# A change to a kernel

A Trainium2 kernel in raw Bass. Each change is traced through the code before it is run; then its result is given, and at the end why.

## The inputs

From the reference program:

~~~python
D_MODEL = 1024
BATCH = 1
SEQ = 512
DEPTH = 2
N_EVEN = (DEPTH + 1) // 2
N_ODD = DEPTH // 2
ALPHA = (2.0 * DEPTH) ** 0.25
BETA = (8.0 * DEPTH) ** -0.25
LN_EPS = 1e-5
NEG_INF = -1e30
D_S5 = D_MODEL // 2
S5_GROUP = 16
S5_GROUPS = D_S5 // S5_GROUP
S5_STATE = 64
DT_MIN = 0.001
DT_MAX = 0.1
D_CONV = D_MODEL // 2
CONV_WIDTH = 31
EVEN_IN = D_S5 + 2 * D_CONV
HEAD_DIM = 64
N_HEADS = D_MODEL // HEAD_DIM
N_KV_HEADS = 4
GQA = N_HEADS // N_KV_HEADS
CMP_LEN = 32
CMP_STRIDE = 16
SEL_LEN = 64
N_SELECT = 16
WINDOW = 512
Q_BLOCK = 64
FORCE_BONUS = 1e4
ROPE_THETA = 10000.0
Q_WIDTH = N_HEADS * HEAD_DIM
KV_WIDTH = N_KV_HEADS * HEAD_DIM
GATE_WIDTH = 3 * N_HEADS
ODD_IN = Q_WIDTH + 6 * KV_WIDTH + GATE_WIDTH
N_EXPERTS = 64
TOP_K = 8
D_EXPERT = D_MODEL // 4
D_SHARED = D_MODEL // 4
ROUTE_SCALE = 2.5
EXPERT_BLOCK = 128
kernel_name = "s5_conformer_nsa_moe_hybrid"
~~~

The reference program's inputs, by name, type and shape:

~~~text
x: float32 [1, 512, 1024]
ev_w_in: float32 [1, 1024, 1536]
ev_b_in: float32 [1, 1536]
s5_lam_re: float32 [1, 32, 64]
s5_lam_im: float32 [1, 32, 64]
s5_log_dt: float32 [1, 32]
s5_b_re: float32 [1, 32, 64, 16]
s5_b_im: float32 [1, 32, 64, 16]
s5_c_re: float32 [1, 32, 16, 64]
s5_c_im: float32 [1, 32, 16, 64]
s5_d: float32 [1, 32, 16]
s5_w_glu: float32 [1, 512, 512]
s5_b_glu: float32 [1, 512]
cv_w: float32 [1, 31, 512]
cv_b: float32 [1, 512]
cv_ln_g: float32 [1, 512]
cv_ln_b: float32 [1, 512]
ev_w_out: float32 [1, 1024, 1024]
od_w_in: float32 [1, 1024, 2608]
cmp_w_k: float32 [1, 32, 64, 64]
cmp_w_v: float32 [1, 32, 64, 64]
cmp_pe_k: float32 [1, 32, 64]
cmp_pe_v: float32 [1, 32, 64]
od_w_out: float32 [1, 1024, 1024]
ln1_g: float32 [2, 1024]
ln1_b: float32 [2, 1024]
ln2_g: float32 [2, 1024]
ln2_b: float32 [2, 1024]
router_w: float32 [2, 1024, 64]
router_b: float32 [2, 64]
ex_w_gate: float32 [2, 64, 1024, 256]
ex_w_up: float32 [2, 64, 1024, 256]
ex_w_down: float32 [2, 64, 256, 1024]
sh_w_gate: float32 [2, 1024, 256]
sh_w_up: float32 [2, 1024, 256]
sh_w_down: float32 [2, 256, 1024]
~~~

## The kernel

This version passes the check below. Parts that the changes do not touch are left out, as marked.

~~~python
from contextlib import ExitStack
import numpy as np
from concourse import mybir
from concourse.bass import IndirectOffsetOnAxis, ds
BF16 = mybir.dt.bfloat16
F32, F32R, U32, I32 = mybir.dt.float32, mybir.dt.float32r, mybir.dt.uint32, mybir.dt.int32
ALU, ACT, AX = mybir.AluOpType, mybir.ActivationFunctionType, mybir.AxisListType
class Names:
    pass
P = 128
SEQ, D, NT = 512, 1024, 4
KC = D // P
E, TOPK, DE = 64, 8, 256
HC = DE // P
ALPHA, EPS, ROUTE_SCALE = 4.0 ** 0.25, 1e-5, 2.5
HP = P // 2
STEPS, SLOTS = 3, 4
MIN_ROUNDS, MAX_ROUNDS = SEQ * TOPK // P // SLOTS, 31
# ... lines 19 to 21 left out
class Part:
    def __init__(self, nc, name):
        self.nc, self.name, self.stack, self.sems = nc, name, ExitStack(), []
    def __enter__(self):
        return self
    def __exit__(self, *exc):
        done = self.stack.__exit__(*exc)
        if exc[0] is None and self.sems:
            self.nc.clear_and_free_semaphores(self.sems)
            self.nc.all_engine_barrier()
        return done
    def sb(self, name, shape, dtype=F32):
        return self.stack.enter_context(self.nc.sbuf_tensor(f"{self.name}_{name}", shape, dtype))
    def ps(self, name, shape, dtype=F32):
        return self.stack.enter_context(self.nc.psum_tensor(f"{self.name}_{name}", shape, dtype))
    def sem(self, name):
        self.sems.append(self.nc.alloc_semaphore(f"{self.name}_{name}"))
        return self.sems[-1]
class Chain:
    def __init__(self, sem):
        self.sem, self.count = sem, 0
    def mark(self, instruction):
        instruction.then_inc(self.sem, 1)
        self.count += 1
        return self.count
    def link(self, engine, instruction):
        engine.wait_ge(self.sem, self.mark(instruction))
def emit_transposes(pe, x_sb, ident, banks, done, evacuated):
    for c in range(KC):
        if c >= 2:
            pe.wait_ge(evacuated[c % 2], c // 2)
        for i in range(NT):
            mm = pe.transpose(banks[c % 2][:, i * P:(i + 1) * P],
                              x_sb[:, i, :].rearrange("t (k c) -> t c k", c=KC)[:, c, :], ident)
        mm.then_inc(done, 1)
# ... lines 57 to 63 stand in the diff
        owner_id = s.sb("owner_id", [1, NBT], I32)
        last_round = s.sb("last_round", [E, 1], I32)
        per_slot = 2 * KC * DE + HC * D
        weights = s.sb("weights", [P, (SLOTS - 1) * per_slot])
        wide = g.wide[:].rearrange("p k d -> p (k d)")
        spaces = [weights[:, j * per_slot:(j + 1) * per_slot] for j in range(SLOTS - 1)] + [wide[:, 0:per_slot]]
# ... lines 70 to 88 left out
        scores, biased, rest, sel, gate, pos = [early[:, q * NT * E:(q + 1) * NT * E].rearrange("p (i e) -> p i e", i=NT) for q in range(6)]
        posT, selT, gateT = [early[0:E, 6 * NT * E + q * SEQ:6 * NT * E + (q + 1) * SEQ] for q in range(3)]
        flat_xgT = xgT[:].rearrange("p k t -> p (k t)")
        rw = flat_xgT[:, 0:KC * E].rearrange("p (c e) -> p c e", c=KC)
        gleft = flat_xgT[:, KC * E:KC * E + NT * NBT].rearrange("p (i b) -> p i b", i=NT)
        rb = s.sb("rb", [P, E])
        top = s.sb("top", [P, NT, 8])
# ... lines 96 to 103 left out
        large, small, spilt = s.sb("large", [E, NBT]), s.sb("small", [E, NBT]), s.sb("spilt", [E, NBT])
        owner, ownbase, below = s.sb("owner", [E, NBT]), s.sb("ownbase", [E, NBT]), s.sb("below", [E, NBT])
# ... lines 106 to 113 stand in the diff
        nchunk_ready, incl_done, owner_ready = s.sem("nchunk_ready"), s.sem("incl_done"), s.sem("owner_ready")
        ids_done, below_ready, rank_done = s.sem("ids_done"), s.sem("below_ready"), s.sem("rank_done")
# ... lines 116 to 131 left out
        half_done, folded, summed, stored = s.sem("half_done"), s.sem("folded"), s.sem("summed"), s.sem("stored")
        adds = Chain(s.sem("adds"))
        dve_steps = Chain(s.sem("dve_steps"))
        block = s.stack.enter_context(nc.Block())
        def load_gu(sp, e, j):
            for k, src in enumerate((w["ex_w_gate"], w["ex_w_up"])):
                sp.dma_start(wgu[j][:, k], src[layer, ds(e, 1)].rearrange("o (p c) f -> p (o c) f", c=KC)).then_inc(gu_landed[j], 16)
        def load_dn(sp, e, j):
            sp.dma_start(wdn[j][:, :, :], w["ex_w_down"][layer, ds(e, 1)].rearrange("o (p c) n -> p (o c) n", c=HC)).then_inc(dn_landed[j], 16)
        def rounds(eng):
            eng.wait_ge(owners, 2)
            last = eng.value_load(last_round[0:1, 0:1], min_val=MIN_ROUNDS - 1, max_val=MAX_ROUNDS - 1)
# ... lines 144 to 156 left out
            return k == STEPS - 1 and not (type(t) is int and t < 0)
        def later(t, k, n):
# ... lines 159 to 172 stand in the diff
                load_gu(sp, e, j)
# ... lines 174 to 217 left out
            if out is None:
                sp.wait_ge(summed, 1)
                g.load_wide(sp, w["od_w_in_heads"].rearrange("(p c) f -> p c f", c=KC)[:, :, 0:D])
            else:
                for i in range(NT):
                    norm.wait_tile(sp, i)
# ... lines 224 to 226 left out
        def _(pool):
# ... lines 228 to 261 left out
            for t, last in rounds(pool):
                for k in range(STEPS):
                    if not last:
                        gather_next(t, k)
# ... lines 266 to 280 stand in the diff
                for k in range(a, b):
                    mm = pe.matmul(bG[:, :], g.xT[:, k, i * P:(i + 1) * P], sgu[:, :, k, :],
                                   start=(k == 0), stop=(k == KC - 1))
                if b == KC:
                    mm.then_inc(sh_gu_done, 1)
# ... lines 286 to 354 left out
            def down(t, k):
# ... lines 356 to 366 left out
                for half in range(2):
                    cols = slice(half * 512, (half + 1) * 512)
                    for n in range(HC):
                        if not paired(t, k):
                            mm = pe.matmul(bY[half][:, :], hidT[:, n, :], wdn[j][:, n, cols], start=(n == 0), stop=(n == HC - 1))
                        else:
                            for h in range(2):
# ... lines 374 to 382 stand in the diff
                    pe.matmul(bS[:, i * E:(i + 1) * E], c["ones"], sel[:, j, :], start=False, stop=(j == i - 1))
# ... lines 384 to 394 stand in the diff
                pe.transpose(bX[0][0:E, i * P:(i + 1) * P], pos[:, i, :], c["ident"])
                mm = pe.transpose(bX[1][0:E, i * P:(i + 1) * P], gate[:, i, :], c["ident"])
            mm.then_inc(tt_done, 1)
# ... lines 398 to 404 stand in the diff
                pe.matmul(bX[0][:, i * NBT:(i + 1) * NBT], posT[:, i * P:(i + 1) * P], owner[:], start=True, stop=False)
                pe.matmul(bX[0][:, i * NBT:(i + 1) * NBT], c["negones"][0:E, :], ownbase[:], start=False, stop=True)
                mm = pe.matmul(bX[1][:, i * NBT:(i + 1) * NBT], gateT[:, i * P:(i + 1) * P], owner[:], start=True, stop=True)
            mm.then_inc(tab_done, 1)
            pe.wait_ge(below_ready, 1)
# ... lines 410 to 417 stand in the diff
            slot_list(-1, 2)
            shared_gate_up(2, 0, 4)
            slot_list(0, 0)
            shared_gate_up(2, 4, 8)
# ... lines 422 to 425 left out
            shared_gate_up(3, 0, 8)
# ... lines 427 to 449 left out
            for i in range(NT):
                if i >= 2:
                    pe.wait_ge(folded, i - 1)
                for r in range(ON_PE):
                    pe.wait_ge(landed[i][r // 2], 16)
                    for h in range(2):
                        mm = pe.matmul(bsum[i % 2][h][:, :], c["ident"], pieces[4 * i + r // 2][:, r % 2, h * 512:(h + 1) * 512],
                                       start=(r == 0), stop=(r == ON_PE - 1))
# ... lines 458 to 468 stand in the diff
                    act.wait_ge(sh_hid_ready, i)
                act.activation(sil[:], bG[:, 0:DE], ACT.Silu).then_inc(sh_silu_ready, 1)
            def shared_copy_hidden(i):
# ... lines 472 to 474 left out
                act.activation(hidT[:].rearrange("p c t -> p (c t)"), bH[:, 0:DE], ACT.Copy).then_inc(sh_hidT_ready, 1)
            def copy_rows(t, k):
                act.wait_ge(xT_done, step_no(t, k) + 1)
                act.activation(xgT[:, 0:4, :].rearrange("p k t -> p (k t)"), bX[0][:, :], ACT.Copy).then_inc(xT_a, 1)
# ... lines 479 to 484 left out
            def copy_hidden(t, k):
                act.wait_ge(hidT_done, step_no(t, k) + 1)
                act.activation(hidT[:].rearrange("p c t -> p (c t)"), bH[:, 0:DE], ACT.Copy).then_inc(hidT_ready, 1)
            def scale(t, k):
# ... lines 489 to 493 left out
                act.activation(y[k][:, 0:512], bY[0][:, :], ACT.Copy, scale=sgate[k][:, 0:1]).then_inc(y_a, 1)
            shared_silu(0)
            act.wait_ge(tab_done, 1)
            act.activation(entry[:, :, :, 6], bX[1][:, 0:NT * NBT].rearrange("p (i b) -> p i b", i=NT), ACT.Copy).then_inc(gate_hi, 1)
            act.wait_ge(rank_done, 1)
            act.activation(entry[:, :, :, 5], bL[:, 0:NT * NBT].rearrange("p (i b) -> p i b", i=NT), ACT.Copy).then_inc(tables, 1)
# ... lines 500 to 513 left out
            for t, last in rounds(act):
                for k in range(STEPS):
                    copy_hidden(t, k)
                    if not last or k + 1 < STEPS:
                        silu(*later(t, k, 1))
                    if not last or k + 2 < STEPS:
                        copy_rows(*later(t, k, 2))
                    scale(t, k)
            for i in range(NT):
# ... lines 523 to 531 stand in the diff
                    dve.wait_ge(sh_hidT_done, i)
                dve.tensor_tensor(hid[:], sil[:], bG[:, DE:2 * DE], ALU.mult).then_inc(sh_hid_ready, 1)
            def shared_sum(i):
# ... lines 535 to 537 left out
                for h in range(2):
                    cols = slice(h * 512, (h + 1) * 512)
                    last = dve.scalar_tensor_tensor(g.x[:, i, cols], g.x[:, i, cols], ALPHA, bY[h][:, :],
                                                    ALU.mult, ALU.add)
                last.then_inc(acc_ready, 1)
            def one_hot(t, k):
# ... lines 544 to 546 left out
                if not paired(t, k):
                    dve.tensor_tensor(hot[:], c["slotno"].unsqueeze(1).to_broadcast([P, NT, P]),
                                      posb[:, :, ds(slot(t, k), 1)].to_broadcast([P, NT, P]), ALU.is_equal).then_inc(hot_ready, 1)
                else:
                    for h in range(2):
                        last = dve.tensor_tensor(hot2[h][:, :, HP * h:HP * h + HP], c["slotno"][:, 0:HP].unsqueeze(1).to_broadcast([P, NT, HP]),
                                                 posb[:, :, ds(slot(t, k) + h, 1)].to_broadcast([P, NT, HP]), ALU.is_equal)
                    last.then_inc(hot_ready, 1)
            def take_list(t, k):
# ... lines 556 to 560 left out
                dve.tensor_scalar(free1[:], bL[:, 9:10], 1.0, c["negtrash"], ALU.subtract, ALU.mult).then_inc(listed_ready, 1)
                dve.wait_ge(listed_ready, b + 1)
                dve.tensor_tensor(idx[k][:], listed[k][:, 0:2], free1[:].to_broadcast([P, 2]), ALU.add).then_inc(idx_ready, 1)
# ... lines 564 to 570 left out
            def copy_rows(t, k):
                dve.wait_ge(xT_done, step_no(t, k) + 1)
                dve.tensor_copy(xgT[:, 4:8, :].rearrange("p k t -> p (k t)"), bX[1][:, :]).then_inc(xT_v, 1)
# ... lines 574 to 579 left out
            def scale(t, k):
# ... lines 581 to 584 left out
                    dve.wait_ge(scattered[k], 16 * uses(t, k))
                dve.tensor_scalar(y[k][:, 512:1024], bY[1][:, :], sgate[k][:, 0:1], None, ALU.mult).then_inc(y_v, 1)
# ... lines 587 to 601 stand in the diff
            dve.tensor_reduce(nchunk[:], over[:], AX.X, ALU.add).then_inc(nchunk_ready, 1)
            dve.tensor_tensor(pos.rearrange("p i e -> p (i e)"), bS[:, 0:NT * E],
                              sel.rearrange("p i e -> p (i e)"), ALU.mult).then_inc(pos_ready, 1)
            link(dve.tensor_tensor(gate, scores, sel, ALU.mult))
            link(dve.tensor_reduce(gsum[:], gate, AX.X, ALU.add))
            link(dve.reciprocal(ginv[:], gsum[:]))
            for i in range(NT):
                last = dve.tensor_scalar(gate[:, i, :], gate[:, i, :], ginv[:, i:i + 1], ROUTE_SCALE, ALU.mult, ALU.mult)
            last.then_inc(gate_ready, 1)
# ... lines 611 to 621 left out
            dve.wait_ge(dve_steps.sem, dve_steps.count - 1)
# ... lines 623 to 630 left out
            link(dve.tensor_tensor(small[:], small[:], spilt[:], ALU.add))
            dve.tensor_tensor(owner[:], large[:], small[:], ALU.add).then_inc(owner_ready, 1)
# ... lines 633 to 639 stand in the diff
            dve.wait_ge(tt_done, 1)
            dve.tensor_copy(posT, bX[0][0:E, :]).then_inc(tt_ready, 1)
            dve.tensor_copy(gateT, bX[1][0:E, :]).then_inc(tt_ready, 1)
            dve.tensor_scalar(selT, bX[0][0:E, :], 0.5, None, ALU.is_gt).then_inc(tt_ready, 1)
            dve.wait_ge(tab_done, 1)
            dve.tensor_copy(posb[:, :, 0:NBT], bX[0][:, 0:NT * NBT].rearrange("p (i b) -> p i b", i=NT)).then_inc(tables, 1)
            gates = bX[1][:, 0:NT * NBT].rearrange("p (i b) -> p i b", i=NT)
# ... lines 647 to 693 left out
            for i in range(NT):
                dve.wait_ge(half_done, i + 1)
                for h in range(2):
                    cols = slice(h * 512, (h + 1) * 512)
                    last = adds.mark(dve.tensor_tensor(g.x[:, i, cols], g.x[:, i, cols], bsum[i % 2][h][:, :], ALU.add))
                dve.wait_ge(adds.sem, last)
                dve.sem_inc(folded, 1)
                for r in range(ON_PE, TOPK):
                    if r < TOPK - 1:
                        adds.link(dve, add_row(i, r))
                    else:
                        add_row(i, r).then_inc(summed, 1)
                dve.wait_ge(summed, i + 1)
# ... lines 707 to 743 left out
def make_wide(nc, g):
    g.wide = nc.alloc_sbuf_tensor("wide", [P, KC, D], F32)
    g.wide_landed = nc.alloc_semaphore("wide_landed")
    loads = []
    def load_wide(sp, source):
        loads.append(source)
        sp.dma_start(g.wide[:], source).then_inc(g.wide_landed, 16)
    def wait_wide(pe):
# ... lines 752 to 776 stand in the diff
    def dve_tile(self, dve, i):
        for h in range(2):
            last = self.steps.mark(dve.bn_stats(self.stats[:, i, h, :], self.g.x[:, i, h * 512:(h + 1) * 512]))
        dve.wait_ge(self.steps.sem, last)
        dve.bn_aggr(self.mv[:, i, :], self.stats[:, i, :, :]).then_inc(self.mv_ready, 1)
        dve.wait_ge(self.mv_ready, i + 1)
        dve.scalar_tensor_tensor(self.g.x[:, i, :], self.g.x[:, i, :], self.mv[:, i, 0:1], self.gamma[:],
# ... lines 784 to 846 stand in the diff
LC = P // GS
NCH = SEQ // LC
NPAIR = (TAPS + 1) // 2
# ... lines 850 to 854 left out
for _name, _n in (("b_in", 12), ("b_glu", 4), ("cv_b", 4), ("ln_g", 4), ("ln_b", 4), ("taps", CT * 2 * NPAIR),
# ... lines 856 to 858 left out
NCOLS = COLS["ident2"][1]
# ... lines 860 to 874 left out
def even_mixer(nc, g, w, yT):
    with Part(nc, "even") as outer:
        e = Names()
        cols = outer.sb("cols", [P, NCOLS])
        e.cols = cols
# ... lines 880 to 893 left out
def even_in_project(nc, g, w, e):
    with Part(nc, "evin") as s:
# ... lines 896 to 904 left out
        bank = [s.ps(f"bank{k}", [P, 512]) for k in range(8)]
        win_landed = [s.sem(f"win_landed{k}") for k in range(3)]
        cols_loaded, bc_loaded, cleared, bdiag_ready = s.sem("cols_loaded"), s.sem("bc_loaded"), s.sem("cleared"), s.sem("bdiag_ready")
        xt_done, xt_a, xt_v = s.sem("xt_done"), s.sem("xt_copied_act"), s.sem("xt_copied_dve")
        done, u_ready, u_stored, u_moved = s.sem("product_done"), s.sem("u_ready"), s.sem("u_stored"), s.sem("u_moved")
# ... lines 910 to 914 left out
        dve_steps = Chain(s.sem("dve_steps"))
        col = e.col
        block = s.stack.enter_context(nc.Block())
# ... lines 918 to 920 left out
        def _(sp):
# ... lines 922 to 924 left out
            sp.dma_start(e.cols[:], w["columns"]).then_inc(cols_loaded, 16)
# ... lines 926 to 941 left out
        def _(pool):
            pool.memset(e.bdiag[:], 0.0).then_inc(cleared, 1)
            for k in range(2):
                pool.memset(e.h2[k][:, :, 0:TAPS - 1], 0.0).then_inc(cleared, 1)
                pool.memset(e.h2[k][:, :, TAPS - 2 + SEQ], 0.0).then_inc(cleared, 1)
            pool.wait_ge(cleared, 5)
            pool.wait_ge(bc_loaded, 32)
            for q in range(2):
                for k in range(2):
                    pool.tensor_copy(e.bdiag[HP * q:HP * q + HP, :, k, GS * q:GS * q + GS], e.b[HP * q:HP * q + HP, k]).then_inc(bdiag_ready, 1)
        @block.tensor
        def _(pe):
# ... lines 954 to 956 left out
            pe.wait_ge(xt_a, 4)
            pe.wait_ge(xt_v, 4)
# ... lines 959 to 979 left out
            for n, f in enumerate(order):
# ... lines 981 to 989 left out
                mm.then_inc(done, 1)
# ... lines 991 to 1033 left out
        def _(dve):
# ... lines 1035 to 1126 left out
            for t in range(CT):
# ... lines 1128 to 1130 left out
                for k in range(2):
                    rows = slice(HP * k, HP * k + HP)
                    for a in range(2):
                        at = TAPS - 1 - a
                        last = dve.scalar_tensor_tensor(e.h2[k][HP * a:HP * a + HP, t, at:at + SEQ], bank[2 + n % 6][rows, :],
                                                        col["b_in"][rows, 4 + t:5 + t], sig[rows, t % 2, :], ALU.add, ALU.mult)
                last.then_inc(h_ready, 1)
def s5_and_conv(nc, g, e, yT):
    with Part(nc, "s5") as s:
# ... lines 1140 to 1148 left out
        dve_steps = Chain(s.sem("dve_steps"))
# ... lines 1150 to 1155 left out
        block = s.stack.enter_context(nc.Block())
# ... lines 1157 to 1159 left out
        def _(sp):
            sp.wait_ge(cleared, 1)
            for m in range(LC):
                at = GS * (LC - 1 - m)
                for q in range(2):
                    sp.dma_start(toep[GS * m:GS * m + GS].rearrange("p (j q) c -> p q j c", q=2)[:, q, :, at:P],
                                 e.kern[GS * q:GS * q + GS, :, 0:P - at]).then_inc(toep_ready, 16)
            for h in range(2):
                sp.wait_ge(y_copied, 2 * h + 2)
                for l in range(LC):
                    sp.dma_start(g.y_s5_dram[h * 2 * P:(h + 1) * 2 * P, l, :].rearrange("(g h) k -> h g k", h=GS),
                                 ysb[GS * l:GS * l + GS, G // 2 * h:G // 2 * (h + 1), :]).then_inc(y_stored[h], 16)
                sp.wait_ge(y_stored[h], 16 * LC)
                for t in range(2 * h, 2 * h + 2):
                    sp.dma_start(yT[:, t, :], g.y_s5_dram[t * P:(t + 1) * P].rearrange("c l k -> c (l k)")).then_inc(y_moved, 16)
            sp.wait_ge(y_moved, 64)
        @block.gpsimd
        def _(pool):
            pool.memset(toep[:], 0.0).then_inc(cleared, 1)
            pool.memset(state[:, :, :, 0], 0.0).then_inc(padded, 1)
# ... lines 1180 to 1224 left out
        def _(act):
            for b in range(4):
                h, q = b // 2, b % 2
                act.wait_ge(y_done, h + 1)
                act.activation(ysb[:, G // 2 * h:G // 2 * (h + 1), :].rearrange("p (j q) k -> p q j k", q=2)[:, q],
                               bY[b][:, :].rearrange("p (j k) -> p j k", k=NCH), ACT.Copy).then_inc(y_copied, 1)
                if b == 1:
                    act.wait_ge(conv_done, 1)
                    act.activation(yT[:, CT, :], conv_bank[0][:, :], ACT.Identity, bias=col["cv_b"][:, 0:1]).then_inc(conv_copied, 1)
            for t in range(1, CT):
                act.wait_ge(conv_done, t + 1)
                act.activation(yT[:, CT + t, :], conv_bank[t][:, :], ACT.Identity, bias=col["cv_b"][:, t:t + 1]).then_inc(conv_copied, 1)
# ... lines 1237 to 1279 left out
        sq, std, rstd, eps = s.sb("sq", [P, CT, SEQ]), s.sb("std", [P, SEQ]), s.sb("rstd", [P, SEQ]), s.sb("eps", [P, 1])
        bank = [s.ps(f"bank{k}", [P, 512]) for k in range(4)]
# ... lines 1282 to 1284 left out
        mean_done, cen_ready, sq_ready, var_done, std_ready, rstd_ready, norm_ready = (
            s.sem("mean_done"), s.sem("cen_ready"), s.sem("sq_ready"), s.sem("var_done"), s.sem("std_ready"), s.sem("rstd_ready"), s.sem("norm_ready"))
        eps_ready = s.sem("eps_ready")
        col, uT = e.col, e.uT
        block = s.stack.enter_context(nc.Block())
        @block.sync
        def _(sp):
            sp.dma_start(wglu[:], w["s5_w_glu"][0].rearrange("(c p) f -> p c f", p=P)).then_inc(wglu_landed, 16)
            g.load_wide(sp, w["ev_w_out"][0].rearrange("(c p) n -> p c n", p=P))
        @block.tensor
        def _(pe):
            for k in range(CT):
                mm = pe.matmul(bM[:, :], g.c["ones"], yT[:, CT + k, :], start=(k == 0), stop=(k == CT - 1))
            mm.then_inc(mean_done, 1)
            pe.wait_ge(wglu_landed, 16)
            pe.wait_ge(gl_ready, CT)
            for f in range(CT):
                if f == 1:
                    pe.wait_ge(sq_ready, CT)
                    for k in range(CT):
                        mm = pe.matmul(bV[:, :], g.c["ones"], sq[:, k, :], start=(k == 0), stop=(k == CT - 1))
                    mm.then_inc(var_done, 1)
                for k in range(CT):
                    mm = pe.matmul(bank[f][:, :], wglu[:, k, f * P:(f + 1) * P], gl[:, k, :], start=(k == 0), stop=(k == CT - 1))
                mm.then_inc(glu_done, 1)
# ... lines 1310 to 1372 left out
def odd_in_project(nc, g, w, a):
    with Part(nc, "oddin") as s:
        win = s.sb("win", [P, KC, ODD_IN - KC_COL])
        raw, turned = s.sb("raw", [P, 2, SEQ]), s.sb("turned", [P, 2, 2, SEQ])
        bank = [s.ps(f"bank{k}", [P, 512]) for k in range(8)]
        landed = [s.sem(f"landed{k}") for k in range(2)]
        xt_done, xt_a, xt_v = s.sem("xt_done"), s.sem("xt_copied_act"), s.sem("xt_copied_dve")
        done, raw_ready, rot_done, turned_ready, roped = s.sem("product_done"), s.sem("raw_ready"), s.sem("rot_done"), s.sem("turned_ready"), s.sem("roped")
        v_done, v_ready, vc_ready = s.sem("v_done"), s.sem("v_ready"), s.sem("vc_ready")
        block = s.stack.enter_context(nc.Block())
# ... lines 1383 to 1387 left out
        def _(sp):
            src = w["od_w_in_heads"].rearrange("(p c) f -> p c f", c=KC)
            for k, (lo, hi) in enumerate(((KC_COL, KS_COL), (KS_COL, ODD_IN))):
                sp.dma_start(win[:, :, lo - KC_COL:hi - KC_COL], src[:, :, lo:hi]).then_inc(landed[k], 16)
            for k, name in enumerate(("cmp_w_k", "cmp_w_v")):
                for half in range(2):
                    sp.dma_start(a.cw[k][64 * half:64 * half + 64], w[name][0].rearrange("l d e -> d l e")).then_inc(a.cw_landed[k], 16)
            for k, name in enumerate(("kc", "vc")):
                sp.dma_start(a.kT[name][:, NP2, 0:CLEN], w["pe_columns"][:, k * CLEN:(k + 1) * CLEN]).then_inc(a.pe_landed, 16)
        @block.tensor
        def _(pe):
# ... lines 1399 to 1407 left out
            for n in range(NR):
                cols, _ = roped_tiles[n]
# ... lines 1410 to 1457 left out
        def _(dve):
            for k in range(1, KC, 2):
                dve.wait_ge(xt_done, k + 1)
                dve.tensor_copy(g.xT[:, k, :], bank[1][:, :]).then_inc(xt_v, 1)
            for n in range(NR):
                dve.wait_ge(raw_ready, n + 1)
                if n >= 2:
                    dve.wait_ge(roped, n - 1)
                dve.tensor_tensor(turned[:, n % 2, 0, :], raw[:, n % 2, :], g.c["cos"], ALU.mult)
                dve.wait_ge(rot_done, n + 1)
                dve.tensor_tensor(turned[:, n % 2, 1, :], bank[4 + n % 2][:, :], g.c["sin"], ALU.mult).then_inc(turned_ready, 1)
        @block.gpsimd
        def _(pool):
            for name in ("kc", "vc"):
                pool.memset(a.kT[name][:, NP2, CLEN:], 0.0)
            for n in range(NR):
                pool.wait_ge(turned_ready, n + 1)
                pool.tensor_tensor(roped_tiles[n][1], turned[:, n % 2, 0, :], turned[:, n % 2, 1, :], ALU.add).then_inc(roped, 1)
def compress(nc, g, w, a):
    with Part(nc, "cmp") as s:
        cw = a.cw
        shift = s.sb("shift", [P, 2])
        vT = s.sb("vT", [P, NP2, 2 * 32])
        bank = [s.ps(f"bank{k}", [P, 512]) for k in range(3)]
        done, shift_ready, ready, vt_done, v_ready = (
            s.sem("products_done"), s.sem("shift_ready"), s.sem("ready"), s.sem("vt_done"), s.sem("v_ready"))
        cleared = s.sem("cleared")
        block = s.stack.enter_context(nc.Block())
        @block.gpsimd
        def _(pool):
            pool.memset(vT[:], 0.0).then_inc(cleared, 1)
            pool.memset(a.kcmp[:, :, NCMP:], 0.0).then_inc(cleared, 1)
        @block.tensor
        def _(pe):
            for k in range(2):
                pe.wait_ge(a.cw_landed[k], 32)
            pe.wait_ge(a.pe_landed, 32)
            for n in range(CLEN):
                for k, name in enumerate(("kc", "vc")):
                    for half in range(2):
                        rows, outs = slice(64 * half, 64 * half + 64), slice(64 * (half ^ k), 64 * (half ^ k) + 64)
                        mm = pe.matmul(bank[k][outs, 0:(NP2 + 1) * NCMP], cw[k][rows, n, :],
                                       a.kT[name][rows, :, n:n + CSTRIDE * (NCMP - 1) + 1:CSTRIDE],
                                       start=(n == 0), stop=(n == CLEN - 1))
            mm.then_inc(done, 1)
            pe.wait_ge(ready, 3)
            for u in range(NP2):
                mm = pe.transpose(bank[2][0:64, u * P:(u + 1) * P], vT[:, u, :], g.c["ident"])
            mm.then_inc(vt_done, 1)
        @block.vector
        def _(dve):
            dve.wait_ge(done, 1)
            for k in range(2):
                dve.tensor_copy(shift[:, k:k + 1], bank[k][:, NP2 * NCMP:NP2 * NCMP + 1]).then_inc(shift_ready, 1)
            dve.wait_ge(shift_ready, 2)
            dve.wait_ge(cleared, 2)
            for k, rows, out in ((0, slice(0, P), a.kcmp[:, :, 0:NCMP]), (1, slice(64, P), vT[0:64, :, 0:NCMP]),
                                 (1, slice(0, 64), vT[64:P, :, 32:32 + NCMP])):
                dve.tensor_scalar(out, bank[k][rows, 0:NP2 * NCMP].rearrange("p (u n) -> p u n", u=NP2),
                                  shift[rows, k:k + 1], None, ALU.add).then_inc(ready, 1)
            dve.wait_ge(vt_done, 1)
            dve.tensor_copy(a.vcmp[:].rearrange("n u d -> n (u d)"), bank[2][0:64, 0:NP2 * P]).then_inc(v_ready, 1)
def attention(nc, g, w, a, yT):
    units = 8 * NT
    with Part(nc, "att") as s:
# ... lines 1523 to 1533 left out
        inv_ready, coef_ready, scaled = s.sem("inv_ready"), s.sem("coef_ready"), s.sem("scaled")
# ... lines 1535 to 1537 left out
        block = s.stack.enter_context(nc.Block())
# ... lines 1539 to 1561 left out
        def _(sp):
            g.load_wide(sp, w["od_w_out_heads"].rearrange("(c p) n -> p c n", p=P))
        @block.tensor
        def _(pe):
            def scores(n, out, key, done):
# ... lines 1567 to 1648 left out
        def _(act):
            copy = lambda out, in_: act.activation(out, in_, ACT.Copy)
            for k in range(units + 3):
                if k < units:
# ... lines 1653 to 1659 left out
                    for d in hosted(k):
                        act.wait_ge(c_shifted, d + 1)
                        flat = cp[d % 2][:].rearrange("p i h n -> p (i h n)")
                        act.activation(flat, flat, ACT.Exp, scale=-1.0).then_inc(c_exp, 1)
# ... lines 1664 to 1672 left out
                if k >= 6 and k % NT == 2:
# ... lines 1674 to 1676 left out
                    copy(yT[:, NU * pair + j, :], bO[d % 2][:, :]).then_inc(o_copied, 1)
        @block.vector
        def _(dve):
            def mask(n, hb):
                i, width = n % NT, (n % NT + 1) * P
                bank, half = (bSel, bWin)[hb // 2], hb % 2
                dve.tensor_tensor_reduce(prob[n % 3][:, hb, 0:width], bank[:, half, 0:width], g.c["causal"][:, (NT - 1 - i) * P:NT * P],
                                         1.0, 3e38, ALU.add, ALU.min, low[n % 2][:, hb:hb + 1]).then_inc(masked, 1)
# ... lines 1685 to 1707 left out
            def scale(n):
# ... lines 1709 to 1716 left out
                for hb in range(4):
                    dve.tensor_scalar(prob[n % 3][:, hb, 0:width], prob[n % 3][:, hb, 0:width], coef[n % 2][:, hb:hb + 1], None,
                                      ALU.mult).then_inc(scaled, 1)
# ... lines 1720 to 1742 left out
def program(nc, w, out, where):
    g = Names()
    g.h_dram = [nc.dram_tensor(f"h{layer}", (SEQ, D), F32, kind="Internal").ap() for layer in range(2)]
    g.y_dram = [nc.dram_tensor(f"y{layer}", (SEQ * TOPK, D), F32, kind="Internal").ap() for layer in range(2)]
    g.u_dram, g.y_s5_dram = (nc.dram_tensor(k, (DS5, LC, NCH), F32, kind="Internal").ap() for k in ("u_s5", "y_s5"))
    load_constants(nc, g, w["const_table"], where)
    g.x = nc.alloc_sbuf_tensor("x_sb", [P, NT, D], F32)
    g.xT = nc.alloc_sbuf_tensor("xT", [P, KC, SEQ], F32)
# ... lines 1751 to 1760 stand in the diff
def kernel(**inputs):
# ... lines 1762 to 1774 left out
~~~

## The check

Each version is built for the chip and then run in the instruction-level simulator with its race detector on. The run must end, and the outputs must be finite and agree with the reference within bounds. A version can fail by a data race, a semaphore race, a deadlock, NaN or inf, wrong values, a read of memory that it has not written, or a refusal by the build. The simulator fills memory that was never written with NaN and refuses most reads of bytes that still belong to an earlier tile. The race detector takes semaphore waits and drains, with what follows from them, as order. Queue order serves between TensorE's matmuls and transposes, except in the row-tile case below; on another engine it does not order a compute instruction's write after an earlier compute instruction's read, whatever the distance. It also counts as data races, when nothing orders them, two engines on one PSUM bank and 32-partition quadrant, reads included; two matmuls from different row tiles of one tiling mode into one bank and quadrant; and two Pool instructions in which different Q7 cores both read or both write the same 16 partitions, the cores being counted from each operand's start partition. A wait on an engine's compute instruction covers its earlier compute instructions. Most reads of SBUF or PSUM bytes last written under another tensor's name are refused, padding included.

## Change 1, to the kernel above

~~~diff
--- before.py
+++ after.py
@@ -57,7 +57,9 @@
 def moe_layer(nc, g, w, layer, out=None):
     with Part(nc, f"moe{layer}") as s:
         h_dram, y_dram = g.h_dram[layer], g.y_dram[layer]
-        norm = Norm(s, g, w["ln2_g"][layer], w["ln2_b"][layer], alone=True)
+        scale_row, shift_row = s.sb("ln_g", [P, D]), s.sb("ln_b", [P, D])
+        norm1 = Norm(s, g, "ln1", w["ln1_g"][layer], w["ln1_b"][layer], scale_row, shift_row)
+        norm = Norm(s, g, "ln2", w["ln2_g"][layer], w["ln2_b"][layer], scale_row, shift_row)
         c = g.c
         posb = s.sb("posb", [P, NT, NBT + SLOTS])
         entry = s.sb("entry", [P, NT, NBT, NLIST], BF16)
@@ -106,8 +108,10 @@
         bank = [s.ps(f"bank{k}", [P, 512]) for k in range(8)]
         bX, bL, bG, bH, bY, bS = bank[0:2], bank[2], bank[3], bank[4], bank[5:7], bank[7]
         bsum = [bX, [bL, bS]]
+        bout = bank[3:7]
         ON_PE = 5
         loaded, shared_loaded, h_written = s.sem("router_loaded"), s.sem("shared_loaded"), s.sem("h_written")
+        out_done, added = s.sem("out_done"), s.sem("out_added")
         xt_done, xt_a, xt_v = s.sem("xt_done"), s.sem("xt_copied_act"), s.sem("xt_copied_dve")
         logits_done, scores_ready = s.sem("logits_done"), s.sem("scores_ready")
         sel_ready, gate_ready, pos_done, pos_ready = s.sem("sel_ready"), s.sem("gate_ready"), s.sem("pos_done"), s.sem("pos_ready")
@@ -159,14 +163,17 @@
             return t + (k + n) // STEPS, (k + n) % STEPS
         @block.sync
         def _(sp):
+            norm1.load(sp)
             sp.dma_start(rw, w["router_w"][layer].rearrange("(p c) e -> p c e", c=KC)).then_inc(loaded, 16)
             sp.dma_start(rb[:], w["router_b"][layer].partition_broadcast(P)).then_inc(loaded, 16)
             sp.dma_start(sgu[:, 0], w["sh_w_gate"][layer].rearrange("(p c) f -> p c f", c=KC)).then_inc(shared_loaded, 16)
             sp.dma_start(sgu[:, 1], w["sh_w_up"][layer].rearrange("(p c) f -> p c f", c=KC)).then_inc(shared_loaded, 16)
             sp.dma_start(sdn, w["sh_w_down"][layer].rearrange("(p c) n -> p c n", c=HC)).then_inc(shared_loaded, 16)
             for i in range(NT):
+                norm1.wait_tile(sp, i)
                 sp.dma_start(h_dram[i * P:(i + 1) * P, :], g.x[:, i, :]).then_inc(h_written, 16)
             norm.load(sp)
+            sp.wait_ge(out_done, 2 * NT)
             sp.wait_ge(owners, 2)
             for n, j in ((0, 3), (1, 0), (2, 1)):
                 e = sp.value_load(owner_id[0:1, n:n + 1], min_val=0, max_val=E - 1)
@@ -266,15 +273,31 @@
                     send(t, k)
         @block.tensor
         def _(pe):
-            emit_transposes(pe, g.x, c["ident"], bX, xt_done, (xt_a, xt_v))
-            pe.wait_ge(loaded, 32)
-            pe.wait_ge(xt_a, 4)
-            pe.wait_ge(xt_v, 4)
-            for i in range(NT):
+            def out_project(i, h):
+                n = 2 * i + h
+                if n >= 4:
+                    pe.wait_ge(added, n - 3)
+                for k in range(KC):
+                    mm = pe.matmul(bout[n % 4][:, :], g.xT[:, k, i * P:(i + 1) * P], g.wide[:, k, h * 512:(h + 1) * 512],
+                                   start=(k == 0), stop=(k == KC - 1))
+                mm.then_inc(out_done, 1)
+            def x_transposes(i):
+                norm1.wait_tile(pe, i)
+                if i:
+                    pe.wait_ge(xt_a, i)
+                    pe.wait_ge(xt_v, i)
+                for n in range(KC):
+                    mm = pe.transpose(bX[n // 4][:, (n % 4) * P:(n % 4 + 1) * P],
+                                      g.x[:, i, :].rearrange("t (k c) -> t c k", c=KC)[:, n, :], c["ident"])
+                mm.then_inc(xt_done, 1)
+            def logits(i):
+                pe.wait_ge(loaded, 32)
+                pe.wait_ge(xt_a, i + 1)
+                pe.wait_ge(xt_v, i + 1)
                 for k in range(KC):
                     mm = pe.matmul(bL[:, i * E:(i + 1) * E], g.xT[:, k, i * P:(i + 1) * P], rw[:, k, :],
                                    start=(k == 0), stop=(k == KC - 1))
-            mm.then_inc(logits_done, 1)
+                mm.then_inc(logits_done, 1)
             def shared_gate_up(i, a, b):
                 if a == 0 and i:
                     pe.wait_ge(sh_hid_ready, i)
@@ -374,9 +397,28 @@
                                 mm = pe.matmul(bY[half][HP * h:HP * h + HP, :], hidT[:, n, HP * h:HP * h + HP], wdn[2 + h][:, n, cols],
                                                start=(n == 0), stop=(n == HC - 1))
                 mm.then_inc(dn_done, 1)
+            g.wait_wide(pe)
+            out_project(0, 0)
+            out_project(0, 1)
+            out_project(1, 0)
+            x_transposes(0)
+            out_project(1, 1)
+            logits(0)
+            out_project(2, 0)
+            x_transposes(1)
+            out_project(2, 1)
+            logits(1)
+            out_project(3, 0)
+            x_transposes(2)
+            out_project(3, 1)
+            logits(2)
             pe.wait_ge(shared_loaded, 48)
+            pe.wait_ge(added, 2 * NT - 3)
             shared_gate_up(0, 0, 4)
-            pe.wait_ge(sel_ready, 1)
+            x_transposes(3)
+            logits(3)
+            shared_gate_up(0, 4, 8)
+            pe.wait_ge(sel_ready, 2)
             for i in range(NT):
                 pe.matmul(bS[:, i * E:(i + 1) * E], c["upto"], sel[:, i, :], start=True, stop=(i == 0))
                 for j in range(i):
@@ -384,11 +426,11 @@
             for i in range(NT):
                 mm = pe.matmul(bS[0:E, 256:257], sel[:, i, :], c["ones"][:, 0:1], start=(i == 0), stop=(i == NT - 1))
             mm.then_inc(pos_done, 1)
-            shared_gate_up(0, 4, 6)
+            shared_gate_up(1, 0, 2)
             pe.wait_ge(nchunk_ready, 1)
             pe.matmul(bH[0:E, 260:262], c["upto"][0:E, 0:E], nchunk[:], start=True, stop=True)
             pe.matmul(bH[0:E, 264:266], c["ones"][0:E, 0:E], nchunk[:], start=True, stop=True).then_inc(incl_done, 1)
-            shared_gate_up(0, 6, 8)
+            shared_gate_up(1, 2, 4)
             pe.wait_ge(pos_ready, 1)
             pe.wait_ge(gate_ready, 1)
             for i in range(NT):
@@ -398,7 +440,7 @@
             pe.wait_ge(owner_ready, 1)
             pe.matmul(bS[0:1, 300:300 + NBT], c["rowno"][0:E, 0:1], owner[:], start=True, stop=True)
             pe.matmul(bS[0:E, 0:NBT], c["upto"][0:E, 0:E], owner[:], start=True, stop=True).then_inc(ids_done, 1)
-            shared_gate_up(1, 0, 4)
+            shared_gate_up(1, 4, 8)
             pe.wait_ge(owner_ready, 2)
             pe.wait_ge(tt_ready, 3)
             for i in range(NT):
@@ -410,8 +452,8 @@
             for i in range(NT):
                 mm = pe.matmul(bL[:, i * NBT:(i + 1) * NBT], selT[:, i * P:(i + 1) * P], below[:], start=True, stop=True)
             mm.then_inc(rank_done, 1)
-            shared_gate_up(1, 4, 8)
             shared_transposes(0)
+            pe.wait_ge(added, 2 * NT)
             shared_down(0)
             shared_transposes(1)
             pe.wait_ge(tables, TABLES)
@@ -458,11 +500,20 @@
                 mm.then_inc(half_done, 1)
         @block.scalar
         def _(act):
-            for k in range(0, KC, 2):
-                act.wait_ge(xt_done, k + 1)
-                act.activation(g.xT[:, k, :], bX[0][:, :], ACT.Copy).then_inc(xt_a, 1)
-            act.wait_ge(logits_done, 1)
-            act.activation(scores.rearrange("p i e -> p (i e)"), bL[:, 0:NT * E], ACT.Sigmoid).then_inc(scores_ready, 1)
+            def copy_x(i):
+                act.wait_ge(xt_done, i + 1)
+                act.activation(g.xT[:, 0:4, i * P:(i + 1) * P], bX[0][:, :].rearrange("p (k t) -> p k t", k=4), ACT.Copy).then_inc(xt_a, 1)
+            norm1.act_tile(act, 0)
+            copy_x(0)
+            norm1.act_tile(act, 1)
+            copy_x(1)
+            norm1.act_tile(act, 2)
+            copy_x(2)
+            norm1.act_tile(act, 3)
+            copy_x(3)
+            for a, b in ((0, NT - 1), (NT - 1, NT)):
+                act.wait_ge(logits_done, b)
+                act.activation(scores[:, a:b, :].rearrange("p i e -> p (i e)"), bL[:, a * E:b * E], ACT.Sigmoid).then_inc(scores_ready, 1)
             def shared_silu(i):
                 act.wait_ge(sh_gu_done, i + 1)
                 if i:
@@ -523,9 +574,23 @@
                 norm.act_tile(act, i)
         @block.vector
         def _(dve):
-            for k in range(1, KC, 2):
-                dve.wait_ge(xt_done, k + 1)
-                dve.tensor_copy(g.xT[:, k, :], bX[1][:, :]).then_inc(xt_v, 1)
+            def add_out(i, h):
+                n, cols = 2 * i + h, slice(h * 512, (h + 1) * 512)
+                dve.wait_ge(out_done, n + 1)
+                dve.scalar_tensor_tensor(g.x[:, i, cols], g.x[:, i, cols], ALPHA, bout[n % 4][:, :],
+                                         ALU.mult, ALU.add).then_inc(added, 1)
+            def copy_x(i):
+                dve.wait_ge(xt_done, i + 1)
+                dve.tensor_copy(g.xT[:, 4:8, i * P:(i + 1) * P], bX[1][:, :].rearrange("p (k t) -> p k t", k=4)).then_inc(xt_v, 1)
+            norm1.dve_begin(dve)
+            for i in range(NT):
+                add_out(i, 0)
+                if i:
+                    copy_x(i - 1)
+                add_out(i, 1)
+                dve.wait_ge(added, 2 * i + 2)
+                norm1.dve_tile(dve, i)
+            copy_x(NT - 1)
             def shared_hidden(i):
                 dve.wait_ge(sh_silu_ready, i + 1)
                 if i:
@@ -587,15 +652,18 @@
             link = lambda ins: dve_steps.link(dve, ins)
             mark = dve_steps.mark
             dve.wait_ge(loaded, 32)
-            dve.wait_ge(scores_ready, 1)
-            link(dve.tensor_tensor(biased, scores, rb[:].unsqueeze(1).to_broadcast([P, NT, E]), ALU.add))
-            for i in range(NT):
-                last = mark(dve.max(top[:, i, :], biased[:, i, :]))
-            dve.wait_ge(dve_steps.sem, last)
-            for i in range(NT):
-                last = mark(dve.match_replace(rest[:, i, :], top[:, i, :], biased[:, i, :], -3e38))
-            dve.wait_ge(dve_steps.sem, last)
-            dve.tensor_tensor(sel, rest, biased, ALU.not_equal).then_inc(sel_ready, 1)
+            for a, b in ((0, NT - 1), (NT - 1, NT)):
+                dve.wait_ge(scores_ready, 1 if a == 0 else 2)
+                link(dve.tensor_tensor(biased[:, a:b, :], scores[:, a:b, :], rb[:].unsqueeze(1).to_broadcast([P, b - a, E]), ALU.add))
+                for i in range(a, b):
+                    last = mark(dve.max(top[:, i, :], biased[:, i, :]))
+                dve.wait_ge(dve_steps.sem, last)
+                for i in range(a, b):
+                    last = mark(dve.match_replace(rest[:, i, :], top[:, i, :], biased[:, i, :], -3e38))
+                dve.wait_ge(dve_steps.sem, last)
+                dve.tensor_tensor(sel[:, a:b, :], rest[:, a:b, :], biased[:, a:b, :], ALU.not_equal).then_inc(sel_ready, 1)
+            shared_hidden(0)
+            dve.wait_ge(sel_ready, 2)
             dve.wait_ge(pos_done, 1)
             link(dve.tensor_copy(cnt[:], bS[0:E, 256:257]))
             link(dve.tensor_scalar(over[:].rearrange("e v k -> e (v k)"), c["thresholds"][0:E, :], cnt[:, 0:1], None, ALU.is_lt))
@@ -633,7 +701,6 @@
             link(dve.tensor_scalar(ownbase[:], c["aslot"][0:E, :], excl[:, 0:1], float(P), ALU.subtract, ALU.mult))
             link(dve.tensor_tensor(ownbase[:], ownbase[:], large[:], ALU.mult))
             dve.scalar_tensor_tensor(ownbase[:], small[:], small_base[:, 0:1], ownbase[:], ALU.mult, ALU.add).then_inc(owner_ready, 1)
-            shared_hidden(0)
             dve.wait_ge(ids_done, 1)
             dve.tensor_copy(owner_id[0:1, :], bS[0:1, 300:300 + NBT]).then_inc(owners, 1)
             dve.tensor_copy(below[:], bS[0:E, 0:NBT]).then_inc(below_ready, 1)
@@ -752,25 +819,20 @@
         pe.wait_ge(g.wide_landed, 16 * len(loads))
     g.load_wide, g.wait_wide = load_wide, wait_wide
 class Norm:
-    def __init__(self, s, g, gamma, beta, alone=False):
-        self.g, self.alone = g, alone
-        self.gamma, self.beta = s.sb("ln_g", [P, D]), s.sb("ln_b", [P, D])
+    def __init__(self, s, g, tag, gamma, beta, scale, shift):
+        self.g, self.gamma, self.beta = g, scale, shift
         self.gamma_dram, self.beta_dram = gamma, beta
-        self.stats, self.mv = s.sb("ln_stats", [P, NT, 2, 6]), s.sb("ln_mv", [P, NT, 2])
-        self.std, self.rstd, self.eps = s.sb("ln_std", [P, NT]), s.sb("ln_rstd", [P, NT]), s.sb("ln_eps", [P, 1])
-        self.loaded, self.eps_ready = s.sem("ln_loaded"), s.sem("ln_eps_ready")
-        self.mv_ready, self.std_ready, self.rstd_ready = s.sem("ln_mv_ready"), s.sem("ln_std_ready"), s.sem("ln_rstd_ready")
-        self.centred, self.scaled = s.sem("ln_centred"), s.sem("ln_scaled")
-        self.done, self.last_done = s.sem("ln_done"), s.sem("ln_last_done")
-        self.steps = Chain(s.sem("ln_dve_steps"))
+        self.stats, self.mv = s.sb(f"{tag}_stats", [P, NT, 2, 6]), s.sb(f"{tag}_mv", [P, NT, 2])
+        self.std, self.rstd, self.eps = s.sb(f"{tag}_std", [P, NT]), s.sb(f"{tag}_rstd", [P, NT]), s.sb(f"{tag}_eps", [P, 1])
+        self.loaded, self.eps_ready = s.sem(f"{tag}_loaded"), s.sem(f"{tag}_eps_ready")
+        self.mv_ready, self.std_ready, self.rstd_ready = s.sem(f"{tag}_mv_ready"), s.sem(f"{tag}_std_ready"), s.sem(f"{tag}_rstd_ready")
+        self.centred, self.done = s.sem(f"{tag}_centred"), s.sem(f"{tag}_done")
+        self.steps = Chain(s.sem(f"{tag}_dve_steps"))
     def load(self, sp):
         sp.dma_start(self.gamma[:], self.gamma_dram.partition_broadcast(P)).then_inc(self.loaded, 16)
         sp.dma_start(self.beta[:], self.beta_dram.partition_broadcast(P)).then_inc(self.loaded, 16)
     def wait_tile(self, engine, i):
-        if i < NT - 1:
-            engine.wait_ge(self.done, i + 1)
-        else:
-            engine.wait_ge(self.last_done, 1)
+        engine.wait_ge(self.done, i + 1)
     def dve_begin(self, dve):
         dve.memset(self.eps[:], EPS).then_inc(self.eps_ready, 1)
         dve.wait_ge(self.loaded, 32)
@@ -784,63 +846,14 @@
                                  ALU.subtract, ALU.mult).then_inc(self.centred, 1)
         dve.wait_ge(self.std_ready, i + 1)
         dve.reciprocal(self.rstd[:, i:i + 1], self.std[:, i:i + 1]).then_inc(self.rstd_ready, 1)
-        if self.alone or i == NT - 1:
-            dve.wait_ge(self.centred, i + 1)
-            dve.wait_ge(self.rstd_ready, i + 1)
-            dve.scalar_tensor_tensor(self.g.x[:, i, :], self.g.x[:, i, :], self.rstd[:, i:i + 1], self.beta[:],
-                                     ALU.mult, ALU.add).then_inc(self.done if i < NT - 1 else self.last_done, 1)
+        dve.wait_ge(self.centred, i + 1)
+        dve.wait_ge(self.rstd_ready, i + 1)
+        dve.scalar_tensor_tensor(self.g.x[:, i, :], self.g.x[:, i, :], self.rstd[:, i:i + 1], self.beta[:],
+                                 ALU.mult, ALU.add).then_inc(self.done, 1)
     def act_tile(self, act, i):
         act.wait_ge(self.eps_ready, 1)
         act.wait_ge(self.mv_ready, i + 1)
         act.activation(self.std[:, i:i + 1], self.mv[:, i, 1:2], ACT.Sqrt, bias=self.eps[:, 0:1]).then_inc(self.std_ready, 1)
-        if i < NT - 1 and not self.alone:
-            act.wait_ge(self.centred, i + 1)
-            act.wait_ge(self.rstd_ready, i + 1)
-            act.activation(self.g.x[:, i, :], self.g.x[:, i, :], ACT.Copy, scale=self.rstd[:, i:i + 1]).then_inc(self.scaled, 1)
-    def pool_tile(self, pool, i):
-        if i < NT - 1:
-            pool.wait_ge(self.loaded, 32)
-            pool.wait_ge(self.scaled, i + 1)
-            pool.tensor_tensor(self.g.x[:, i, :], self.g.x[:, i, :], self.beta[:], ALU.add).then_inc(self.done, 1)
-def out_project_norm(nc, name, g, yT, gamma, beta):
-    with Part(nc, name) as s:
-        norm = Norm(s, g, gamma, beta)
-        bank = [s.ps(f"bank{k}", [P, 512]) for k in range(4)]
-        done, summed = s.sem("product_done"), s.sem("summed")
-        block = s.stack.enter_context(nc.Block())
-        @block.sync
-        def _(sp):
-            norm.load(sp)
-        @block.tensor
-        def _(pe):
-            g.wait_wide(pe)
-            for n in range(2 * NT):
-                i, h = n // 2, n % 2
-                if n >= 4:
-                    pe.wait_ge(summed, n - 3)
-                for k in range(KC):
-                    mm = pe.matmul(bank[n % 4][:, :], yT[:, k, i * P:(i + 1) * P], g.wide[:, k, h * 512:(h + 1) * 512],
-                                   start=(k == 0), stop=(k == KC - 1))
-                mm.then_inc(done, 1)
-        @block.vector
-        def _(dve):
-            norm.dve_begin(dve)
-            for i in range(NT):
-                for h in range(2):
-                    n, cols = 2 * i + h, slice(h * 512, (h + 1) * 512)
-                    dve.wait_ge(done, n + 1)
-                    dve.scalar_tensor_tensor(g.x[:, i, cols], g.x[:, i, cols], ALPHA, bank[n % 4][:, :],
-                                             ALU.mult, ALU.add).then_inc(summed, 1)
-                dve.wait_ge(summed, 2 * i + 2)
-                norm.dve_tile(dve, i)
-        @block.scalar
-        def _(act):
-            for i in range(NT):
-                norm.act_tile(act, i)
-        @block.gpsimd
-        def _(pool):
-            for i in range(NT):
-                norm.pool_tile(pool, i)
 DS5, G, GS, NS = 512, 32, 16, 64
 TAPS, CT = 31, 4
 NJ = G * NS // P
@@ -1751,10 +1764,8 @@
     make_wide(nc, g)
     g.ident_loaded, g.consts_loaded, g.x_loaded = (nc.alloc_semaphore(k) for k in ("ident_loaded", "consts_loaded", "x_loaded"))
     even_mixer(nc, g, w, g.xT)
-    out_project_norm(nc, "out0", g, g.xT, w["ln1_g"][0], w["ln1_b"][0])
     moe_layer(nc, g, w, 0)
     odd_mixer(nc, g, w, g.xT)
-    out_project_norm(nc, "out1", g, g.xT, w["ln1_g"][1], w["ln1_b"][1])
     moe_layer(nc, g, w, 1, out[0])
 AS_THEY_ARE = ["x", "ev_w_in", "s5_w_glu", "ev_w_out", "cmp_w_k", "cmp_w_v", "ln1_g", "ln1_b", "ln2_g", "ln2_b", "router_w",
                "router_b", "ex_w_gate", "ex_w_up", "ex_w_down", "sh_w_gate", "sh_w_up", "sh_w_down"]
~~~

### Trace

1. The diff, in order.
 - `scale_row`, `shift_row` become shared buffers; there are two Norms, tags `ln1` and `ln2`.
 - `bout = bank[3:7]` is added over bG, bH and bY; new semaphores are `out_done` and `added`.
 - SP: `norm1.load`, `norm1.wait_tile` before each h store, and `out_done >= 8` before expert loads.
 - PE: `out_project`, per-tile `x_transposes` and `logits`, `logits_done` counted per tile, and shared pieces moved.
 - ACT: per-tile `copy_x`, and the sigmoid split into tiles 0..2 and tile 3.
 - DVE: `add_out`, `copy_x`, norm1 tiles, the selection split, and `shared_hidden(0)` moved earlier.
 - Norm loses its ACT and Pool halves; `out_project_norm` and its two calls disappear.

2. Shared rows. `norm1.load(sp)` writes both rows and DVE waits `loaded >= 32` in `dve_begin`. `norm.load(sp)` overwrites them after `norm1.wait_tile(sp, 3)`, which is `done >= 4`. The fourth `done` belongs to the last instruction that reads `beta`, and a wait on an engine's compute instruction covers its earlier compute instructions, so the gamma reads are finished too. The second Norm has its own `loaded`, so the counts do not mix.

3. Does `copy_x(i)` overwrite projection input in g.xT too early? `out_project(i, h)` reads `g.xT[:, k, i*P:(i+1)*P]`. For i=0, PE issues products n=0, 1, 2 and then `x_transposes(0)`, whose `xt_done` reaches 1 after products 0 and 1. ACT and DVE wait for `xt_done >= 1`. For i=3, products 6 and 7 precede `x_transposes(3)`. The Trainium skill page on TensorE says matmuls complete in program order, so every reader of columns i is complete. Copies of columns 0..127 beside product n=3 on columns 128..255 touch different bytes.

4. Banks of `bout`. n=0..3 use banks 3, 4, 5, 6, and n=4..7 use them again. n=4 waits `added >= 1`, n=7 waits `added >= 4`; each is the add that empties that bank. bG is bank 3, last used by n=4: `added >= 2*NT - 3` = 5 covers it. bH is bank 4, with n=5: the `bH[0:E, 260:262]` product waits `nchunk_ready`, issued on DVE after all adds and with their count waited in `dve.wait_ge(added, 8)`. bY is banks 5 and 6, with n=6 and 7: `pe.wait_ge(added, 2 * NT)` precedes `shared_down(0)`.

5. bX. `x_transposes(i)` for i>=1 waits `xt_a >= i` and `xt_v >= i`, so both halves of the previous tile have been copied. bX[0] receives n=0..3 and bX[1] n=4..7; copies write xT chunks 0:4 and 4:8. For i=3 the waits are at 3 and 3. The banks are empty each time PE returns.

6. Deadlock question at the first tile. PE gives `out_done` 3, then waits norm1's `done >= 1`. DVE needs `out_done` 1 and 2, raises `added` to 2, runs `dve_tile(0)` with ACT's `act_tile(0)` supplying `std_ready`, and raises `done` to 1. DVE then needs `out_done >= 3`, already there, and `xt_done >= 1`, coming. Middle: `add_out(2, 0)` needs n=4, issued before `x_transposes(1)`. Last: `add_out(3, 0)` needs n=6, issued before `x_transposes(2)`, and `add_out(3, 1)` needs n=7, right after. PE's `done >= 4` for tile 3 follows from these. `shared_hidden(0)` needs `sh_silu_ready` 1, hence `sh_gu_done` 1, which PE gives before waiting `sel_ready >= 2`. No cycle appears.

7. bL, the logits bank (bank 2). PE writes `bL[:, i*E:(i+1)*E]` for tiles 0, 1, 2 and `logits_done` becomes 3. PE then waits `shared_loaded` and `added`, does a shared piece, `x_transposes(3)` and `logits(3)`, which waits only
   `pe.wait_ge(loaded, 32)`, `pe.wait_ge(xt_a, i + 1)`, `pe.wait_ge(xt_v, i + 1)`,
   that is xt_a >= 4 and xt_v >= 4. It writes `bL[:, 192:256]` on all 128 partitions.

8. The other side is ACT. After `copy_x(3)`, whose completion makes xt_a 4, it runs the loop for (a, b) = (0, 3): `act.wait_ge(logits_done, b)` with b=3, already met, then the sigmoid on `bL[:, a * E:b * E]` = columns 0..191 of bank 2, all four quadrants. Does anything put that read before `logits(3)`? PE would need a wait on `scores_ready` or a later ACT mark; its waits stop at xt_a 4, raised by the instruction before the sigmoid. Does anything put it after? ACT would need `logits_done >= 4`; it asks only for 3. DVE's `xt_v` 4 comes from `copy_x(NT - 1)`, with no wait on `scores_ready`.

9. So the ACT read of columns 0..191 and eight PE writes into columns 192..255 are both released around xt_a 4. The bytes are disjoint, yet the Trainium skill on PSUM says a TensorE write and a ScalarE read in one bank and quadrant collide whatever the columns. The race check counts that pair. Earlier waits in PE's stream (`added >= 5`, `done >= 4`) do not concern the sigmoid, so the pair stays unordered on any timing.

10. Second sigmoid: b=4 waits `logits_done >= 4`, after the last logits product. Later bL writes by PE follow `sel_ready >= 2`, which DVE gives after `scores_ready` 2. That part is ordered.

11. g.wide: SP waits `out_done >= 8` before the slot 3 load, after all projection reads. The views for `sgu`, `sdn` and `early` are defined in lines left out, so their overlap with wide cannot be settled. Removed Pool work leaves `done` with one incrementer, DVE. Selection slices write tiles 0..2 and then 3 of `biased`, `rest` and `sel`, each linked; the final `sel_ready >= 2` is waited.

12. Weighing: the projection, copy and norm chains close on counts. The split sigmoid against `logits(3)` on bank 2 has no edge in either direction, which should be reported on every schedule as a PSUM bank conflict, before any output comparison. The forecast is a data race.

Verdict before the run: it fails with a data race (chance of passing: 4 in 100).

### Result

The version deadlocked.

~~~text
DeadlockException: Deadlock detected!
simulate(): machine quiescent with 49 timeline(s) still parked — deadlock:
  core 0 I-1198: parked on SemWait { wait: SyncWait { sync_type: semaphore, id: 110, ant_name: Some("moe0_ln1_done"), wait_mode: sem_ge_imm, wait_value: Some(1), wait_reg: None }, receive_overhead_ns: 0 }
  core 0 I-1653: parked on SemWait { wait: SyncWait { sync_type: semaphore, id: 122, ant_name: Some("moe0_h_written"), wait_mode: sem_ge_imm, wait_value: Some(64), wait_reg: None }, receive_overhead_ns: 8 }
  core 0 I-1811: parked on SemWait { wait: SyncWait { sync_type: semaphore, id: 100, ant_name: Some("wide_landed"), wait_mode: sem_ge_imm, wait_value: Some(32), wait_reg: None }, receive_overhead_ns: 29 }
[cut]
~~~

## Trying a fix

The cut message shows one timeline parked on `wide_landed` at 32; `moe0_ln1_done` at 1 and `moe0_h_written` at 64 stand behind it. `wait_wide` takes `16 * len(loads)` when emitted. In `moe0`, the sync block has already emitted `g.load_wide`, so `loads` holds two and the moved `g.wait_wide(pe)` asks for 32. Only `ev_w_out` has been sent, giving 16; the second load follows `sp.wait_ge(summed, 1)`, which needs this PE's own products. The repair can take the count before the sync block, which serves layer 1 too; moving the load ahead of the projection would overwrite `ev_w_out` in `g.wide`, which the projection still reads. The deadlock hid the race of step 9 between the sigmoid's read of bank 2 and `logits(3)`; PE has to wait for `scores_ready` 1 there.

~~~diff
--- before.py
+++ after.py
@@ -110,4 +110,5 @@
         bsum = [bX, [bL, bS]]
         bout = bank[3:7]
+        wide_due = 16 * len(g.wide_loads)
         ON_PE = 5
         loaded, shared_loaded, h_written = s.sem("router_loaded"), s.sem("shared_loaded"), s.sem("h_written")
@@ -398,5 +399,5 @@
                                                start=(n == 0), stop=(n == HC - 1))
                 mm.then_inc(dn_done, 1)
-            g.wait_wide(pe)
+            pe.wait_ge(g.wide_landed, wide_due)
             out_project(0, 0)
             out_project(0, 1)
@@ -417,4 +418,5 @@
             shared_gate_up(0, 0, 4)
             x_transposes(3)
+            pe.wait_ge(scores_ready, 1)
             logits(3)
             shared_gate_up(0, 4, 8)
@@ -818,5 +820,5 @@
     def wait_wide(pe):
         pe.wait_ge(g.wide_landed, 16 * len(loads))
-    g.load_wide, g.wait_wide = load_wide, wait_wide
+    g.load_wide, g.wait_wide, g.wide_loads = load_wide, wait_wide, loads
 class Norm:
     def __init__(self, s, g, tag, gamma, beta, scale, shift):
~~~

Layer 0 now waits for 16 and layer 1 for 48, both already sent. The later 16 in `moe0` comes after `summed`, hence after PE's wait. The new `scores_ready` wait is met by a sigmoid that needs `logits_done` 3 and `xt_done` 4, both given before it, so it closes no cycle. The remaining risk is an overlap in the left-out views of `early`, `sgu` or `sdn`, or a left-out wait; the printed chains otherwise close. Chance of passing: 82 in 100.

The patched version passed the check.

The run confirms that `wide_due` ends the deadlock and that the patched version passes, though it was not run on a chip. It does not prove the `scores_ready` wait alone, as no run tested that hunk by itself. The patch cures the fault and keeps the change. It gives up any overlap of `logits(3)` with the first sigmoid. ACT could instead run that sigmoid before `copy_x(3)`, whose `xt_a` mark would then cover it.

## Why change 1 failed

The number in a wait built from `len(loads)` is fixed when the line is emitted, whatever has been issued by the time PE runs it. The rule comes from the printed `wait_wide`. Before the change, layer 0 called it in `out_project_norm`, a Part built before `moe_layer`. A chip would hang too, since the wait cannot be met; the Trainium skill's page on debugging hangs names unsatisfiable semaphore waits as a cause.

The trace in hindsight. Step 6 went wrong. It says "PE gives `out_done` 3" and never tests PE's first line, `g.wait_wide(pe)`; no other step tests it either. Its "No cycle appears" is false: PE waits for a load that SP issues only after `summed`, and `summed` needs PE.

Steps 7 to 9 name a second fault. The printed code does lack that order, but PE never got that far, so no run showed this race. The patched version orders the pair: PE waits for `scores_ready` 1 before `logits(3)`. Step 12's claim that the conflict should be reported on every schedule is false, because the deadlock comes first on all of them. Its claim that the projection chain closes on counts is false too, since that chain starts with a wait that cannot be met. Step 1 overstates one point: Norm loses only the scaling part of its ACT work, and `act_tile` keeps the `Sqrt`.

To carry over. When a wait whose number is computed from build-time state is moved, or a call that changes that state is, recount the state at the place where the wait is now built, including calls made by block bodies that stand before it.
